# A change to a kernel

A Trainium2 kernel in raw Bass. Each change is traced through the code before it is run; then its result is given, and at the end why.

## The inputs

From the reference program:

~~~python
D_MODEL = 1024
BATCH = 1
SEQ = 256
DEPTH = 1
ATTN_HEADS = 8
ATTN_HEAD_DIM = 64
ATTN_WIDTH = ATTN_HEADS * ATTN_HEAD_DIM
KV_RANK = 256
IDX_HEADS = 8
IDX_DIM = 64
TOPK_MAX = 256
ATTN_QBLOCK = 64
N_BUCKETS = 32
MAX_DISTANCE = 128
SSM_HEADS = 16
SSM_HEAD_DIM = 64
SSM_INNER = SSM_HEADS * SSM_HEAD_DIM
SSM_GROUPS = 2
SSM_STATE = 128
CONV_WIDTH = 4
CONV_CH = SSM_INNER + 2 * SSM_GROUPS * SSM_STATE
SSD_CHUNK = 128
N_EXPERTS = 32
TOP_K = 4
D_EXPERT = D_MODEL
SWIGLU_LIMIT = 7.0
SWIGLU_ALPHA = 1.702
MOE_BLOCK = 128
EPS = 1e-6
SPLIT_SIZES = (ATTN_WIDTH, KV_RANK, IDX_HEADS * IDX_DIM, IDX_DIM, IDX_HEADS, SSM_INNER, CONV_CH, SSM_HEADS, 2 * D_MODEL)
D_IN = sum(SPLIT_SIZES)
DEPTH_2 = 2
D_MIX = D_MODEL
ATTN_WIDTH_2 = D_MIX // 2
ATTN_HEADS_2 = ATTN_WIDTH_2 // ATTN_HEAD_DIM
DILATED_PATTERNS = ((128, 1), (512, 4), (2048, 16))
ROPE_THETA = 10000.0
MLSTM_WIDTH = D_MIX - ATTN_WIDTH_2
MLSTM_HEADS = 4
MLSTM_HEAD_DIM = MLSTM_WIDTH // MLSTM_HEADS
def setup_inputs(seed=0):
    out = dict(first_inputs(seed))
    for name, value in second_inputs(seed + 1).items():
        if name != "x":
            out[name + "_2"] = value
    return out
def setup_inputs(seed=0):
    import zlib
    import numpy as np
    out = dict(_drawn_inputs(seed))
    spreads = {}
    factors = {'kv_norm': 3.515,
     'q_norm': 8.0,
     'k_norm': 7.725,
     'idx_k_ln_w': 4.987,
     'idx_k_ln_b': 6.881,
     'd_skip': 11.408,
     'b_gu': 5.946,
     'b_dn': 5.345,
     'mlstm_conv_b_2': 3.071,
     'ffn_post_g_2': 3.568,
     'conv_b': 4.06,
     'b_router': 3.035,
     'mlstm_head_g_2': 2.694}
    for name, (base, spread) in spreads.items():
        noise = np.random.default_rng([zlib.crc32(name.encode()), seed]).standard_normal(out[name].shape)
        drawn = base * np.exp(spread * noise) if base else spread * noise
        out[name] = __import__('jax').numpy.asarray(drawn.astype(out[name].dtype))
    for name, factor in factors.items():
        out[name] = (out[name] * factor).astype(out[name].dtype)
    return out
~~~

## The kernel

This version passes the check below. Parts that the changes do not touch are left out, as marked.

~~~python
from contextlib import ExitStack
import math
import numpy as np
import concourse.bass as bass
from concourse import mybir
F32 = mybir.dt.float32
I32 = mybir.dt.int32
ACT = mybir.ActivationFunctionType
ALU = mybir.AluOpType
AX = mybir.AxisListType
P = 128
D = 1024
L = 256
KC = D // P
NT = L // P
# ... lines 16 to 19 left out
SH, SG, SN = 16, 2, 128
# ... lines 21 to 23 left out
E, TOP_K, DE = 32, 4, 1024
# ... lines 25 to 31 left out
FF = ((8 * D // 3 + 255) // 256) * 256
FC = FF // P
SLOT = 4096
SLOTS = 4
MOE_SLOTS = 8
TWINS = 2
BANKS = 8
FAR = -3.0e38
NEG = -1.0e30
C_Q, C_KV, C_QI, C_KI = 0, 512, 768, 1280
C_Z, C_XBC, C_DT, C_GATE = 1352, 2376, 3912, 3928
D_IN = C_GATE + 2 * D
class Layout:
    def __init__(self, parts):
        self.at, self.n = {}, 0
        for name, n in parts:
            self.at[name] = (self.n, n)
            self.n += n
# ... lines 50 to 56 stand in the diff
                 ("kv_norm", 2), ("q_norm", 1), ("k_norm", 1), ("ln_w", 1), ("ln_b", 1), ("ssm_norm", KC),
                 ("dt_bias", SH), ("a_log", SH), ("d_skip", SH), ("b_router", E), ("rel_bias", HEADS), ("eps", 1)])
PARAMS2 = Layout([("mix_pre", KC), ("ffn_pre", KC), ("conv_w", 8 * 5), ("conv_b", 8), ("head_g", MH),
                  ("ffn_w", 2 * FC * 3), ("ffn_b", 2 * FC), ("gate_b", 1)])
def constants():
    out = np.zeros((P, CONSTS.n), np.float32)
    def put(name, v):
        a, n = CONSTS.at[name]
        v = np.asarray(v, np.float32)
        out[:v.shape[0], a:a + n] = v.reshape(v.shape[0], n)
    i, j = np.arange(P)[:, None], np.arange(P)[None, :]
    put("ident", i == j)
# ... lines 69 to 74 stand in the diff
    put("causal", np.where(k <= q, 0.0, FAR))
    put("mlstm_mask", np.concatenate([np.where(j >= i, 0.0, NEG), np.zeros((P, P)), np.where(j <= i, 0.0, NEG)], axis=1))
    put("flip", i + j == P - 1)
# ... lines 78 to 91 left out
    pair = np.zeros((P, P))
# ... lines 93 to 97 left out
class Uses:
    def __init__(self, full, free, names, inc=1, base=None, twice=(), first=0):
        n = len(full)
        self.full, self.free, self.inc = full, free, inc
        self.base = list(base or [0] * n)
        self.at = {}
        self.per, self.fills_per, self.filled = [0] * n, [0] * n, {}
        for i, name in enumerate(names):
            assert name not in self.at, name
# ... lines 107 to 113 stand in the diff
    def _value(self, name, it):
        b, u = self.at[name]
        return it * self.per[b] + (self.base[b] + u)
    def empty(self, *name, it=0):
        return self.free[self.at[name][0]], self._value(name, it)
    def ready(self, *name, it=0):
        b = self.at[name][0]
        return self.full[b], it * (self.fills_per[b] * self.inc) + (self.base[b] + self.filled[name]) * self.inc
    def released(self, *name, it=0):
        return self.free[self.at[name][0]], self._value(name, it) + 1
    def fills(self, *name):
        return self.full[self.at[name][0]], self.inc
    def frees(self, *name):
        return self.free[self.at[name][0]], 1
    def after(self, passes=1):
        return [b + passes * p for b, p in zip(self.base, self.fills_per)]
class Steps:
    def __init__(self, eng, sem):
        self.eng, self.sem, self.n = eng, sem, 0
# ... lines 133 to 136 left out
    def restart(self):
# ... lines 138 to 146 stand in the diff
    u += [("dots", 1, g) for g in range(4)] + [("a", 5)] + [("kT", t) for t in range(NT)]
# ... lines 148 to 158 left out
    u += [("ya", 2), ("a", 11)] + [("yT", 1, j) for j in range(2)] + [("ya", 3), ("m", 11)]
    u += [("ys", p) for p in range(4)]
    u += [("x1", 0, 0), ("x1", 0, 1), ("x1", 1, 0), ("nT", 0, 0), ("nT", 0, 1), ("x1", 1, 1), ("nT", 1, 0), ("x1", 1, 2)]
    u += [("rl", 0), ("rl", 1), ("nT", 1, 1), ("nT", 1, 2)]
# ... lines 163 to 170 stand in the diff
    return s
WIN_LAST = [("q", 1), ("qi", 0), ("kw", 1), ("xbc", 1), ("xbc", 3), ("xbc", 5), ("z", 0, 1), ("z", 1, 1)]
# ... lines 173 to 175 left out
QUARTERS = 4
def pair_slots(u):
    return [("gu", u, q, e) for q in range(QUARTERS) for e in range(2)] + [("wd", u, half, e) for half in range(2) for e in range(2)]
PAIR_BANKS = [name for u in range(TWINS) for name in pair_banks(u)]
PAIR_SLOTS = [name for u in range(TWINS) for name in pair_slots(u)]
def layer_banks(l):
    tiles = range(NT)
    u = [("rT", l, j) for j in range(2)] if l == 0 else []
    u += [("aq", l, 0)] + ([("nT", l, 0, 0, j) for j in range(2)] if l == 0 else [])
    u += [("ak", l, 0)] + [("nT", l, 0, 1, j) for j in range(2)]
    u += [("gT", l), ("mqk", l, 0), ("gg", l), ("mqk", l, 1), ("bc", l), ("mqk", l, 2), ("nrT", l), ("mqk", l, 3), ("mt", l)]
    u += [("aq", l, 1), ("mb", l)] + [("rr", l, j) for j in range(4)] + [("ak", l, 1)]
    u += [("qT", l, 0), ("kT", l, 0)] + [("qk", l, i) for i in range(MH)] + [("mv", l, 0), ("qT", l, 1), ("kT", l, 1)]
    u += [("S", l, 0, g) for g in range(4)] + [("mv", l, 1)] + [("S", l, 1, g) for g in range(4)]
    u += [("av", l, 0)] + [("num", l, 0, j) for j in range(4)] + [("av", l, 1)] + [("num", l, 1, j) for j in range(4)]
    u += [("PT", l, 0, j) for j in range(4)] + [("mo", l, 0), ("O", l, 0), ("hT", l, 0)]
    u += [("PT", l, 1, j) for j in range(4)] + [("mo", l, 1), ("hT", l, 1), ("O", l, 1)]
    u += [("mix", l, t, j) for t in tiles for j in range(2)]
    u += [("nT", l, 1, 0, j) for j in range(2)] + [("up", l, 0), ("up", l, 1)] + [("nT", l, 1, 1, j) for j in range(2)]
    u += [("up", l, c) for c in range(2, FC)]
    u += [("down", l, t, j) for t in tiles for j in range(2)]
    if l + 1 < LAYERS:
        u += [("nT", l + 1, 0, 0, j) for j in range(2)]
    return u
# ... lines 200 to 209 left out
def lay_out(i):
# ... lines 211 to 215 left out
    b_ada = np.concatenate([col(i["b_ada"][0, 0:3 * D]), col_pairs(i["b_ada"][0, 3 * D:5 * D]), col(i["b_ada"][0, 5 * D:])], axis=1)
# ... lines 217 to 238 left out
class Arena:
    def __init__(self, ap, at=0):
        self.ap, self.at = ap, at
    def take(self, *dims):
        n = int(np.prod(dims))
        assert self.at + n <= self.ap.shape[1], (self.at, n, self.ap.shape)
        v = self.ap[:, self.at:self.at + n]
        self.at += n
        if len(dims) == 2:
            v = v.rearrange("p (a b) -> p a b", a=dims[0])
        if len(dims) == 3:
            v = v.rearrange("p (a b c) -> p a b c", a=dims[0], b=dims[1])
        return v
def matmul(pe, out, lhsT, rhs, first=True, last=True, **kw):
    return pe.matmul(out, lhsT, rhs, start=first, stop=last, **kw)
# ... lines 254 to 257 left out
class Memory:
    def __init__(self, nc, ctx):
# ... lines 260 to 265 left out
        self.consts, self.params = sb("consts_sb", CONSTS.n), sb("params_sb", PARAMS.n)
        self.mod, self.small, self.route = sb("mod_sb", 48), sb("small", 1024), sb("route", 512)
        self.flag = ctx.enter_context(nc.sbuf_tensor("flag", [P, 1], I32))
        self.work = sb("work", WORK)
# ... lines 270 to 275 left out
        self.psum = ctx.enter_context(nc.psum_tensor("psum", [P, BANKS, 512], F32))
    def K(self, name, rows=P):
        return CONSTS.of(self.consts, name, rows)
    def prm(self, name, rows=P):
        return PARAMS.of(self.params, name, rows)
# ... lines 281 to 283 left out
    def slot(self, i, *dims):
        n = int(np.prod(dims))
        ring, at = (self.ring, i * SLOT) if i < SLOTS else (self.work, WORK - (MOE_SLOTS - i) * SLOT)
        v = ring[:, at:at + n]
        return v.rearrange("p (a b) -> p a b", a=dims[0])
WORK = 26800
PAIRS_OF_HEADS = (0, 1, 4, 5)
class Experts:
    def __init__(self, mem, sem, tag):
# ... lines 293 to 298 left out
        self.down_bias_in = sem("bdn_in" + tag)
# ... lines 300 to 305 stand in the diff
        self.moved = sem("moved" + tag)
        self.step = sem("experts_step" + tag)
        self.mem = mem
        R = Arena(mem.route)
# ... lines 310 to 312 left out
        A = Arena(mem.work)
# ... lines 314 to 322 left out
        assert A.at <= WORK - (MOE_SLOTS - SLOTS) * SLOT
    def load(self, sp, io, S, slot, name, p):
        kind, u, part, e = name
# ... lines 326 to 331 stand in the diff
        sp.dma_start(dst, src.rearrange("a (p k) n -> p (a k) n", p=P)).then_inc(*S.fills(*name))
        sp.nop().then_inc(self.rest_in[part], 16)
    def load_by_halves(self, sp, io, S, slot, names, p, between=None):
        for m in range(2):
            for name in names:
                part, e = name[2:]
                src = io["w_dn"][bass.ds(2 * p + e, 1), part * 512:part * 512 + 512, :].rearrange("a (p m k) n -> m p (a k) n", p=P, m=2)
                sp.dma_start(slot(S.no(name), 4, 1024)[:, 2 * m:2 * m + 2], src[m])\
# ... lines 340 to 345 stand in the diff
            if kind == "gu" and part < QUARTERS - 1:
                return self.quarter_used, (it - turn) * 3 * TWINS + (3 * u + part + 1)
            if kind == "wd" and part == 0:
# ... lines 349 to 352 left out
        for i, name in enumerate(PAIR_SLOTS):
            if i < skip:
                continue
            if i < MOE_SLOTS + 2 and skip:
# ... lines 357 to 359 left out
                continue
            if name[3] == 0:
                earlier = i - MOE_SLOTS
                sp.wait_ge(*last_use(PAIR_SLOTS[earlier], it, int(earlier < 0)))
# ... lines 364 to 369 stand in the diff
        def earlier(name):
# ... lines 371 to 373 left out
        for c in range(4):
            n0 = DE * (c % 2) + 512 * (c // 2)
            pool.dma_start(self.b_gu[32 * c:32 * c + 2, :], io["b_gu"][bass.ds(2 * p, 2), n0:n0 + 512]).then_inc(self.bias_in, 16)
# ... lines 377 to 384 left out
    def pick(self, dve, e2, B=None, it=0, u=0):
# ... lines 386 to 402 left out
    def gather(self, pe, B, psum, pair, it=0, tag=(), banks=(0, 1)):
# ... lines 404 to 426 left out
    def take_gathered(self, act, B, psum, it=0, tag=(), banks=(0, 1)):
# ... lines 428 to 438 left out
    def products(self, pe, mem, B, S, it, u):
        psum, K = mem.psum, mem.K
        columns = (("g", u, 0), ("u", u, 0), ("g", u, 1), ("u", u, 1))
# ... lines 442 to 460 left out
        for q in range(QUARTERS):
            pe.wait_ge(self.rows_ready, it * 4 * TWINS + (4 * u + q + 1))
            ws = []
            for e in range(2):
                pe.wait_ge(*S.ready("gu", u, q, e, it=it))
                ws.append(mem.slot(S.no(("gu", u, q, e)), 2, 2048))
            if q < QUARTERS - 1:
                for k in range(2):
                    for c in range(4):
                        if q == 0 and k == 0:
                            pe.wait_ge(*B.empty(*columns[c], it=it))
# ... lines 472 to 474 left out
                ins.then_inc(self.quarter_used, 1)
# ... lines 476 to 485 stand in the diff
            for i in range(4):
                ins = pe.transpose(psum[:, B.no(("aT", u, half)), i * P:(i + 1) * P],
                                   self.act[:, half].rearrange("p (n k) -> p k n", k=4)[:, i], K("ident"))
# ... lines 489 to 498 left out
        for half in range(2):
# ... lines 500 to 518 left out
        for half in range(2):
# ... lines 520 to 538 left out
        for half in range(2):
# ... lines 540 to 552 left out
    def add_up(self, dve, B, psum, x, it, u):
        for j in range(2):
            dve.wait_ge(*B.ready("dn", u, j, it=it))
            dve.tensor_tensor(self.out[:, j], psum[:, B.no(("dn", u, j))], self.mem.gain[:, j * 512:(j + 1) * 512], ALU.mult)\
               .then_inc(*B.frees("dn", u, j))
        for t in range(NT):
            for j in range(2):
                dve.wait_ge(*B.ready("y", u, t, j, it=it))
                v = x[:, t, j * 512:(j + 1) * 512]
                dve.tensor_tensor(v, v, psum[:, B.no(("y", u, t, j))], ALU.add).then_inc(*B.frees("y", u, t, j))
        dve.wait_ge(*B.released("y", u, NT - 1, 1, it=it))
def first_block(nc, ctx, io, mem):
    sem = lambda n: ctx.enter_context(nc.semaphore(n))
    x, h, psum, mod, gain = mem.x, mem.h, mem.psum, mem.mod, mem.gain
    K, prm, slot = mem.K, mem.prm, mem.slot
    line_one = nc.dram_tensor("bias_line", [1, HEADS * 384], F32, kind="Internal").ap()
    line = nc.dram_tensor("bias_lines", [P, HEADS * 384], F32, kind="Internal").ap()
    bank_full = [sem(f"bank_full{b}") for b in range(BANKS)]
# ... lines 571 to 578 stand in the diff
    params_in = sem("params_in_1")
    small_in = sem("small_in")
# ... lines 581 to 590 stand in the diff
    line_ready, line_out, bias_in = sem("line_ready"), sem("line_out"), sem("bias_in")
    relu_used = sem("relu_used")
# ... lines 593 to 605 left out
    A = Arena(mem.work)
# ... lines 607 to 611 left out
    acc = A.take(3, 512)
# ... lines 613 to 619 left out
    lg_at = A.at
    lg = A.take(HEADS, L)
    keep, score = A.take(NT, L), A.take(NT, L)
    pt_at = A.at
# ... lines 624 to 630 stand in the diff
    top = Arena(mem.work, pt_at + 1024).take(4, L)
    dta_spread = Arena(mem.work, pt_at + 2048).take(NT, P)
    A3 = Arena(mem.work, at)
# ... lines 634 to 644 left out
    SM = Arena(mem.small)
    cond, st, rs = SM.take(KC, 32), SM.take(64), SM.take(64)
    a1, a2 = SM.take(KC), SM.take(KC)
# ... lines 648 to 652 left out
    w_r, brow = SM.take(KC, E), SM.take(1, E)[:, 0]
# ... lines 654 to 656 left out
    ident, ones = K("ident"), K("ones")[:, 0:P]
    def feature_pairs(v):
        return v.rearrange("p (q n k) -> p q k n", q=2, k=2)
    def kpm(ap):
        return ap.rearrange("(k p) n -> p k n", p=P)
    def sync(sp):
        sp.dma_start(mem.params[:, :], io["params"]).then_inc(params_in, 16)
        early = CONSTS.at["ssd_mask"][0]
        sp.dma_start(mem.consts[:, 0:early], io["consts"][:, 0:early]).then_inc(small_in, 16)
        sp.dma_start(x, io["x"].rearrange("(t p) d -> p t d", p=P)).then_inc(x_in, 16)
        order = front_slots()
# ... lines 668 to 675 stand in the diff
        def load(src, *name):
            if order.index(name) >= SLOTS:
                sp.wait_ge(*slot_used(order[order.index(name) - SLOTS]))
            k, n = src.shape[0] // P, src.shape[1]
            sp.dma_start(slot(S.no(name), k, n), kpm(src)).then_inc(*S.fills(*name))
        win = [(C_Q, 512), (C_KV, 512), (C_QI + 256, 328)] + [(C_XBC + 512 * j, 512) for j in range(3)] + \
# ... lines 682 to 693 stand in the diff
                sp.wait_ge(*slot_used(order[order.index(name) - SLOTS]))
                dst = slot(S.no(name), KC, 328 + SH)
                sp.dma_start(dst[:, :, 0:328], kpm(io["w_in"][:, win[2][0]:win[2][0] + 328])).then_inc(*S.fills(*name))
# ... lines 697 to 706 stand in the diff
                load(io["w_in"][:, C_GATE + 512 * j:C_GATE + 512 * j + 512], *name)
            elif kind == "wo":
                load(io["w_attn_o"], *name)
            elif kind == "wso":
# ... lines 711 to 713 left out
        for name in PAIR_SLOTS[0:2]:
            sp.wait_ge(*slot_used(order[order.index(("wout", 0)) - 4 + SP.no(name)]))
# ... lines 716 to 721 left out
        for name in PAIR_SLOTS[6:MOE_SLOTS]:
            sp.wait_ge(*slot_used(("wout", SP.no(name))))
# ... lines 724 to 728 left out
        with sp.If(X.more_rounds(sp)):
# ... lines 730 to 732 left out
            sp.wait_ge(*BP.ready("dn", TWINS - 1, 1, it=ROUNDS * (PAIRS // TWINS) - 1))
        sp.wait_ge(*BP.ready("u", TWINS - 1, 1, it=PAIRS // TWINS - 1))
    def gpsimd(pool):
        pool.memset(cond, 0.0).then_inc(X.zeroed, 1)
        pool.memset(xbc[:, :, 0:3], 0.0).then_inc(X.zeroed, 1)
        pool.memset(dta_spread, 0.0).then_inc(X.zeroed, 1)
# ... lines 739 to 745 stand in the diff
        pool.wait_ge(line_out, 16)
# ... lines 747 to 752 left out
        for l in range(LAYERS):
            n = KC * 16
            pool.dma_start(mem.staged[:, l * PARAMS2.n:(l + 1) * PARAMS2.n], io["params2"][l]).then_inc(mem.staged_in, 16)
            pool.dma_start(mem.staged_gates[:, l * n:(l + 1) * n].rearrange("p (k n) -> p k n", k=KC),
                           kpm(io["w_in_2"][l, :, 3584:3600])).then_inc(mem.staged_in, 16)
# ... lines 758 to 762 left out
        with pool.If(X.more_rounds(pool)):
            with pool.Fori(1, ROUNDS) as r:
                with pool.Fori(0, PAIRS // TWINS) as i:
                    for u in range(TWINS):
                        X.load_biases(pool, io, BP, i * TWINS + u, r * (PAIRS // TWINS) + i, u)
    def tensor(pe, behind):
        pe.wait_ge(params_in, 16)
        pe.wait_ge(small_in, 16)
# ... lines 771 to 788 stand in the diff
            for k in range(KC):
# ... lines 790 to 819 stand in the diff
            return ins
        def by_feature(name, w, c0, rhs=h, kc=KC):
            pe.wait_ge(*B.empty(*name))
            for i in range(2):
                for k in range(kc):
                    ins = matmul(pe, bank(*name)[:, i * L:(i + 1) * L], w[:, k, c0 + i * P:c0 + (i + 1) * P], rhs[:, k],
                                 k == 0, k == kc - 1)
            ins.then_inc(*B.fills(*name))
        def wait_slot(*name):
            pe.wait_ge(*S.ready(*name))
            return slot(S.no(name), KC, 512)
        def transposes(name, blocks):
            pe.wait_ge(*B.empty(*name))
            for i, b in enumerate(blocks):
                ins = pe.transpose(bank(*name)[0:b.shape[1], i * P:(i + 1) * P], b, ident)
            ins.then_inc(*B.fills(*name))
        def first_transposes(i):
# ... lines 837 to 855 stand in the diff
        by_token(("kw",), w, 256, 72 + SH)
        pe.wait_ge(*B.empty("bvec"))
        pe.wait_ge(tables_in, 16)
        matmul(pe, bank("bvec")[0:HEADS, 0:384], prm("rel_bias", BUCKETS), K("bucket", BUCKETS)).then_inc(*B.fills("bvec"))
        def conv_inputs(j):
            w = wait_slot("win", 3 + j)
# ... lines 862 to 1048 left out
        def router(t, ks):
            if 0 in ks:
                pe.wait_ge(*B.empty("rl", t))
            for k in ks:
                if k % 2 == 0:
                    part = [j for j in range(3) if X1_COLS.get((t, j), (0, 0))[0] <= P * k < X1_COLS.get((t, j), (0, 0))[1]][0]
# ... lines 1055 to 1103 left out
    def scalar(act):
        step = Steps(act, act_step)
# ... lines 1106 to 1109 left out
        def take(out, in_, *name, func=ACT.Copy, **kw):
            act.wait_ge(*B.ready(*name))
            act.activation(out, in_, func, **kw).then_inc(*B.frees(*name))
        def bank(*name):
            return psum[:, B.no(name)]
# ... lines 1115 to 1123 left out
        def mean_root(t):
            act.activation(rms[:, t, 0:1], ms[:, t, 1:2], ACT.Sqrt, scale=1.0 / D, bias=ms[:, t, 0:1]).then_inc(var_ready, 1)
        def ada_rows(out, j):
            take(out, bank("a", j), "a", j)
            act.wait_ge(*B.released("a", j))
            act.nop().then_inc(ada_in, 1)
        step(act.activation(rms[:, 0, 0:1], prm("eps"), ACT.Sqrt))
        for t in range(NT):
            act.wait_ge(x_in, 16)
            for j in range(2):
                mean_squares(t, j, z[:, 0, 0:512])
# ... lines 1135 to 1143 stand in the diff
                act.activation(h[:, k], bank("xh", i)[:, c * L:(c + 1) * L], ACT.Identity, scale=a1[:, k:k + 1], bias=mod[:, k:k + 1])\
                    .then_inc(h1_ready[0], 1)
            act.wait_ge(h1_ready[0], i + 2)
            act.nop().then_inc(*B.frees("xh", i))
# ... lines 1148 to 1154 stand in the diff
            take(kw[:, t], bank("kw", t)[:, 0:72 + SH], "kw", t)
# ... lines 1156 to 1176 left out
        for j, dst in enumerate((k_tok, v_tok)):
# ... lines 1178 to 1186 left out
        step(act.activation(dt, dt, ACT.Exp, scale=-1.0))
# ... lines 1188 to 1300 left out
    def vector(dve):
        step = Steps(dve, dve_step)
        TS, TT, STT = dve.tensor_scalar, dve.tensor_tensor, dve.scalar_tensor_tensor
        def bank(*name):
            return psum[:, B.no(name)]
        def two(v, n=2):
            return v.rearrange("p (a b) -> p a b", a=n)
        def take(ins, *name):
            ins.then_inc(*B.frees(*name))
            dve.wait_ge(*B.released(*name))
# ... lines 1311 to 1329 left out
        for t in range(NT):
            dve.wait_ge(var_ready, t + 1)
# ... lines 1332 to 1346 stand in the diff
                TS(h[:, k], bank("xh", i)[:, c * L:(c + 1) * L], a1[:, k:k + 1], mod[:, k:k + 1], ALU.mult, ALU.add)\
                    .then_inc(h1_ready[1], 1)
            dve.wait_ge(h1_ready[1], i + 1)
            dve.nop().then_inc(*B.frees("xh", i))
        for t in range(NT):
            dve.wait_ge(*B.released("q", t))
# ... lines 1353 to 1359 stand in the diff
            dve.wait_ge(*B.released("kw", t))
            step(dve.tensor_reduce(cnt[:, t:t + 1], kw[:, t, 0:64], AX.X, ALU.add))
# ... lines 1362 to 1370 left out
        dve.wait_ge(*B.ready("bvec"))
        dve.tensor_copy(line_sb, bank("bvec")[0:HEADS, 0:384]).then_inc(*B.frees("bvec"))
        dve.wait_ge(*B.released("bvec"))
        dve.nop().then_inc(line_ready, 1)
        for t in range(NT):
            step(TT(dtv[:, t], kw[:, t, 72:72 + SH], prm("dt_bias"), ALU.add))
        signal(STT(out=dt, in0=dtv, scalar=-1.0, in1=dtv, op0=ALU.mult, op1=ALU.max), dt_abs, 1)
# ... lines 1378 to 1409 left out
            step(dve.tensor_tensor_scan(rank, K("ones")[:, 0:n], eq, 0.0, ALU.mult, ALU.add))
# ... lines 1411 to 1413 left out
        for t in range(NT):
# ... lines 1415 to 1430 left out
            causal = two(K("causal"))[:, t, 0:nk]
# ... lines 1432 to 1553 left out
        def norm(t):
# ... lines 1555 to 1614 left out
        dve.nop().then_inc(mem.x_ready, 1)
    return {"sync": sync, "gpsimd": gpsimd, "tensor": tensor, "scalar": scalar, "vector": vector}
def second_block(nc, ctx, io, mem, out):
    sem = lambda n: ctx.enter_context(nc.semaphore(n))
    x, h, psum = mem.x, mem.h, mem.psum
    K, slot = mem.K, mem.slot
    bank_full = [sem(f"bank_full_2_{b}") for b in range(BANKS)]
    bank_free = [sem(f"bank_free_2_{b}") for b in range(BANKS)]
# ... lines 1623 to 1629 stand in the diff
    post_in = [sem("mix_post_in"), sem("ffn_post_in")]
    down_used = sem("down_used")
# ... lines 1632 to 1641 left out
        sem(n) for n in ("tap_ready", "conv2_ready", "gelu_ready", "hid_ready"))
    out_done = sem("out_done")
    ident, ones, flip = K("ident"), K("ones")[:, 0:P], K("flip")
    eps = mem.prm("eps")
    def prm(l, name, rows=P):
        return PARAMS2.of(mem.staged[:, l * PARAMS2.n:(l + 1) * PARAMS2.n], name, rows)
# ... lines 1648 to 1650 left out
    A = Arena(mem.work)
# ... lines 1652 to 1658 left out
    lg_at = A.at
# ... lines 1660 to 1680 left out
    SM = Arena(mem.small)
# ... lines 1682 to 1689 left out
    def half(v, j):
        return v[:, j * 512:(j + 1) * 512]
# ... lines 1692 to 1695 left out
    def bank(*name):
        return psum[:, B.no(name)]
    kinds = ("mix", "down")
    def sync(sp):
        last = {}
# ... lines 1701 to 1709 left out
        for i, name in enumerate(slots):
            kind, l, j = name
# ... lines 1712 to 1715 left out
            if kind == "up":
                dst = slot(S.no(name), KC, 512)
                for part in range(2):
                    src = io["w_up_2"][l, :, part * FF + 256 * j:part * FF + 256 * j + 256]
                    sp.dma_start(dst[:, :, part * 256:part * 256 + 256], src.rearrange("(k p) n -> p k n", p=P)).then_inc(*S.fills(*name))
                continue
            if kind == "down":
                n = min(4, FC - 4 * j)
                src, dst = io["w_down_2"][l, 512 * j:512 * j + n * P, :], slot(S.no(name), n, D)
            else:
                w = io["w_in_2"] if kind == "win" else io["w_out_2"]
                src, dst = w[l, :, 512 * j:512 * j + 512], slot(S.no(name), KC, 512)
# ... lines 1728 to 1733 left out
    def gpsimd(pool):
        step = Steps(pool, pool_step)
# ... lines 1736 to 1739 left out
        def gain_rows(l, s):
            src = bass.AP(tensor=io["post"].tensor, offset=(2 * l + s) * D, ap=[[0, P], [1, D]])
# ... lines 1742 to 1762 left out
    def tensor(pe):
        def empty(*name):
            pe.wait_ge(*B.empty(*name))
        def evicted(*name):
            pe.wait_ge(*B.released(*name))
        def ready(*name):
            pe.wait_ge(*S.ready(*name))
            return slot(S.no(name), KC, 512)
# ... lines 1771 to 1790 left out
        def by_token(kind, l, t, j):
            w = ready("win", l, j)
            token_part((kind, l, t), t, w, range(KC))
        def by_feature(name, w, c0):
            empty(*name)
            for i in range(2):
                for k in range(KC):
                    ins = matmul(pe, bank(*name)[:, i * L:(i + 1) * L], w[:, k, c0 + i * P:c0 + (i + 1) * P], h[:, k],
                                 k == 0, k == KC - 1)
            ins.then_inc(*B.fills(*name))
# ... lines 1801 to 2042 left out
        step = Steps(act, act_step)
        def take(out_, in_, *name, func=ACT.Copy, **kw_):
            act.wait_ge(*B.ready(*name))
            act.activation(out_, in_, func, **kw_).then_inc(*B.frees(*name))
# ... lines 2047 to 2050 left out
        def squares(src, sq, n, j, done=None):
# ... lines 2052 to 2194 left out
    def vector(dve):
        step = Steps(dve, dve_step)
        TS, TT, STT = dve.tensor_scalar, dve.tensor_tensor, dve.scalar_tensor_tensor
        def filled(*name):
            dve.wait_ge(*B.ready(*name))
        def take(ins, *name):
            ins.then_inc(*B.frees(*name))
            dve.wait_ge(*B.released(*name))
# ... lines 2203 to 2256 left out
            step(dve.tensor_tensor_scan(nm_row[0:MH, 0], K("ones", MH), bank("nrT", l)[0:MH, 0:L], 0.0, ALU.mult, ALU.min))
            take(dve.tensor_tensor_scan(nm_row[0:MH, 1], K("ones", MH), bank("nrT", l)[0:MH, L:], 0.0, ALU.mult, ALU.min), "nrT", l)
# ... lines 2259 to 2392 left out
def program(nc, shapes):
    io = {name: nc.dram_tensor(name, shapes[name], F32, kind="ExternalInput").ap() for name in INPUTS}
    out = nc.dram_tensor("out", [L, D], F32, kind="ExternalOutput").ap()
    with ExitStack() as ctx:
        mem = Memory(nc, ctx)
        first = first_block(nc, ctx, io, mem)
# ... lines 2399 to 2427 left out
~~~

## The check

Each version is built for the chip and then run in the instruction-level simulator with its race detector on. The run must end, and the outputs must be finite and agree with the reference within bounds. A version can fail by a data race, a semaphore race, a deadlock, NaN or inf, wrong values, a read of memory that it has not written, or a refusal by the build. The simulator fills memory that was never written with NaN and refuses most reads of bytes that still belong to an earlier tile.

## Change 1, to the kernel above

~~~diff
--- before.py
+++ after.py
@@ -50,7 +50,7 @@
     def of(self, ap, name, rows=P):
         a, n = self.at[name]
         return ap[0:rows, a:a + n]
-CONSTS = Layout([("ident", P), ("tri_le", P), ("tri_ge", P), ("ones", 2 * P), ("ssd_mask", P), ("causal", NT * L),
+CONSTS = Layout([("ident", P), ("tri_le", P), ("tri_ge", P), ("ones", 2 * P), ("halves", 2), ("ssd_mask", P), ("causal", NT * L),
                  ("mlstm_mask", 3 * P), ("flip", P), ("log_count", NT * L), ("cos", NT * 32), ("sin", NT * 32),
                  ("bucket", 384), ("slot_no", CAP), ("pair_row", P), ("stack", 16)])
 PARAMS = Layout([("c", KC), ("norm_mix", KC), ("norm_ffn", KC), ("b_ada", 48), ("conv_w", NX * 4), ("conv_b", NX),
@@ -69,6 +69,7 @@
     put("tri_le", i <= j)
     put("tri_ge", i >= j)
     put("ones", np.ones((P, 2 * P)))
+    put("halves", i % 64 == 32 * np.arange(2)[None, :])
     put("ssd_mask", np.where(i <= j, 0.0, NEG))
     q = np.arange(L).reshape(NT, P).T[:, :, None]
     k = np.arange(L)[None, None, :]
@@ -107,7 +108,7 @@
             b = (first + i) % n
             self.at[name] = (b, self.per[b])
             self.per[b] += 1
-            self.fills_per[b] += 2 if name in twice else 1
+            self.fills_per[b] += twice.get(name, 1) if isinstance(twice, dict) else 2 if name in twice else 1
             self.filled[name] = self.fills_per[b]
     def no(self, name):
         return self.at[name][0]
@@ -138,9 +139,8 @@
         self.eng.sem_clear(self.sem)
         self.n = 0
 def front_banks():
-    u = [("xh", i) for i in range(4)] + [("a", 0), ("mod",)]
-    u += [("q", t) for t in range(NT)] + [("kv", t) for t in range(NT)]
-    u += [("qi", p) for p in range(2)] + [("kw", t) for t in range(NT)] + [("bvec",)]
+    u = [("xh", i) for i in range(4)] + [("a", 0), ("mod", 0)]
+    u += [("q", t) for t in range(NT)] + [("kv",), ("a", 1), ("qi", 1), ("kw", 0), ("mod", 1), ("qi", 0), ("kw", 1), ("bvec",)]
     u += [("xbc", 0), ("xbc", 1), ("a", 4), ("kvT",), ("qT", 0), ("qT", 1), ("kiT",), ("m", 4)]
     u += [("kv_up", s, t) for s in range(2) for t in range(NT)]
     u += [("dots", 0, g) for g in range(4)] + [("xbc", 2), ("xbc", 3)]
@@ -163,8 +163,8 @@
     u += [("cum", t) for t in range(NT)] + [("count",)] + [("hg", j) for j in range(2)]
     return u
 def front_slots():
-    s = [("ada", j) for j in range(4)]
-    s += [("win", 0), ("win", 1), ("win", 2), ("win", 3), ("ada", 4), ("wkv",), ("win", 4), ("ada", 5), ("win", 5)]
+    s = [("ada", 0), ("ada", 1), ("top",), ("ada", 2), ("ada", 3), ("bottom",)]
+    s += [("win", 2), ("win", 3), ("ada", 4), ("wkv",), ("win", 4), ("ada", 5), ("win", 5)]
     s += [("win", 6), ("ada", 6), ("gate", 0), ("win", 7), ("ada", 7), ("ada", 8), ("gate", 1), ("ada", 9), ("gate", 2)]
     s += [("gate", 3), ("ada", 10), ("wo",), ("ada", 11), ("wso", 0), ("wso", 1)]
     s += [("wout", 0), ("wout", 1)]
@@ -300,6 +300,7 @@
         self.down_half = sem("down_half" + tag)
         self.first_eighth = sem("first_eighth" + tag)
         self.rest_in = [sem("rest_in" + tag + str(half)) for half in range(2)]
+        self.quarter_rest = sem("quarter_rest" + tag)
         self.quarter_used = sem("quarter_used" + tag)
         self.zeroed = sem("zeroed" + tag)
         self.weights_in = sem("weights_in" + tag)
@@ -326,6 +327,8 @@
         if kind == "gu":
             src = io["w_gu"][bass.ds(2 * p + e, 1), part * 256:part * 256 + 256, :]
             sp.dma_start(slot(S.no(name), 2, 2048), src.rearrange("a (p k) n -> p (a k) n", p=P)).then_inc(*S.fills(*name))
+            if part == QUARTERS - 1:
+                sp.nop().then_inc(self.quarter_rest, 16)
             return
         dst = slot(S.no(name), 4, 1024)
         src = io["w_dn"][bass.ds(2 * p + e, 1), part * 512:part * 512 + 512, :]
@@ -340,6 +343,12 @@
                     .then_inc(*(S.fills(*name) if m == 0 else (self.rest_in[part], 16)))
             if m == 0 and between is not None:
                 sp.wait_ge(*between)
+    def load_last_quarter(self, sp, io, S, slot, names, p):
+        for k in range(2):
+            for name in names:
+                part, e = name[2:]
+                src = io["w_gu"][bass.ds(2 * p + e, 1), part * 256:part * 256 + 256, :].rearrange("a (p k) n -> k p (a n)", p=P)
+                sp.dma_start(slot(S.no(name), 2, 2048)[:, k], src[k]).then_inc(*(S.fills(*name) if k == 0 else (self.quarter_rest, 16)))
     def load_weights(self, sp, io, S, B, slot, pair, it, skip=0, last=False):
         def last_use(name, it, turn):
             kind, u, part, e = name
@@ -364,6 +373,10 @@
             if last and name[0:3] == ("wd", TWINS - 1, 1):
                 if name[3] == 0:
                     self.load_by_halves(sp, io, S, slot, PAIR_SLOTS[i:i + 2], pair + name[1])
+                continue
+            if last and name[0:3] == ("gu", TWINS - 1, QUARTERS - 1):
+                if name[3] == 0:
+                    self.load_last_quarter(sp, io, S, slot, PAIR_SLOTS[i:i + 2], pair + name[1])
                 continue
             self.load(sp, io, S, slot, name, pair + name[1])
     def load_biases(self, pool, io, B, p, it, u):
@@ -476,10 +489,13 @@
                 if q == 0:
                     weights_and_biases()
             else:
-                for c in range(4):
-                    for k in range(2):
+                for k in range(2):
+                    if k == 1:
+                        pe.wait_ge(self.quarter_rest, it * 32 * TWINS + 32 * (u + 1))
+                    for c in range(4):
                         ins = column(c, q, k, ws)
-                    ins.then_inc(*B.fills(*columns[c]))
+                        if k == 1:
+                            ins.then_inc(*B.fills(*columns[c]))
         def flip(half):
             pe.wait_ge(self.act_ready, it * 2 * TWINS + (2 * u + half + 1))
             pe.wait_ge(*B.empty("aT", u, half, it=it))
@@ -571,8 +587,8 @@
     bank_free = [sem(f"bank_free{b}") for b in range(BANKS)]
     slot_full = [sem(f"slot_full{b}") for b in range(MOE_SLOTS)]
     B = Uses(bank_full, bank_free, front_banks())
-    S = Uses(slot_full[0:SLOTS], slot_full[0:SLOTS], front_slots(), inc=16, twice=[("win", 2)])
-    BP = Uses(bank_full, bank_free, PAIR_BANKS, base=B.after())
+    S = Uses(slot_full[0:SLOTS], slot_full[0:SLOTS], front_slots(), inc=16, twice={("win", 2): 2, ("ada", 0): 4, ("ada", 2): 4, ("ada", 1): 2, ("ada", 3): 2})
+    BP = Uses(bank_full, bank_free, PAIR_BANKS, base=B.after(), first=1)
     SP = Uses(slot_full, slot_full, PAIR_SLOTS, inc=16, base=S.after() + [0] * (MOE_SLOTS - SLOTS), first=2)
     mem.experts_done = BP.ready("dn", TWINS - 1, 1, it=PAIRS // TWINS - 1)
     mem.x_part = lambda t, j: BP.released("y", TWINS - 1, t, j, it=PAIRS // TWINS - 1)
@@ -581,10 +597,11 @@
     tables_in = sem("tables_in")
     act_step, dve_step = sem("act_step"), sem("dve_step")
     cond_ready = sem("cond_ready")
-    ada_done, ada_in, ada_tail = sem("ada_done"), sem("ada_rows_in"), sem("ada_tail_in")
+    ada_done, ada_in, ada_tail = sem("ada_done"), sem("ada_rows_in"), [sem("scale_tail_left_in"), sem("scale_tail_right_in")]
     mod_ready = sem("mod_ready")
     var_ready = sem("var_ready")
     rstd_ready = sem("rstd_ready")
+    q_in, top_used = [sem("q_top_in"), sem("q_bottom_in")], sem("top_used")
     h1_ready = [sem("h1_left"), sem("h1_right")]
     router_in = sem("router_in")
     tok_ready = sem("tok_ready")
@@ -624,7 +641,7 @@
     pt = A.take(16, P)
     A2 = Arena(mem.work, lg_at)
     kvl, ki2, kvT, kw = A2.take(NT, 256), A2.take(NT, P), A2.take(2, L), A2.take(NT, 72 + SH)
-    acc_first = Arena(mem.work, lg_at).take(1, 512)[:, 0]
+    first_rows = (Arena(mem.work, lg_at).take(1, 512)[:, 0], acc[:, 0])
     xh = sig.rearrange("p k t -> p (k t)")[:, 0:NT * D].rearrange("p (t d) -> p t d", t=NT)
     tmp = Arena(mem.work, pt_at).take(2, 512)
     relu = Arena(mem.work, pt_at).take(2, 2, L)
@@ -668,8 +685,10 @@
         def slot_used(name):
             kind, j = name[0], name[-1]
             if kind == "ada":
-                return ada_done, j + 1
-            return B.ready(*{"win": WIN_LAST[j] if kind == "win" else None, "wkv": ("kv_up", 1, 1), "wo": ("ya", 3),
+                return (ada_done, j // 2 + 1) if j in (0, 2) else B.ready("a", j // 2 if j < 4 else j)
+            if kind == "top":
+                return top_used, 1
+            return B.ready(*{"bottom": ("qi", 0),"win": WIN_LAST[j] if kind == "win" else None, "wkv": ("kv_up", 1, 1), "wo": ("ya", 3),
                              "gate": ("ga", 1 + 2 * j) if kind == "gate" else None,
                              "wso": ("ys", 1 + 2 * j) if kind == "wso" else None,
                              "wout": ("x1", 1, 2 * j) if kind == "wout" else None}[kind])
@@ -682,12 +701,29 @@
               [(C_Z + 512 * j, 512) for j in range(2)]
         for name in front_slots():
             kind, j = name[0], name[-1]
-            if kind == "ada" and j < 3:
-                load(io["w_ada"][256 * j:256 * j + 256, 0:2 * D], *name)
-            elif name == ("ada", 3):
-                dst = slot(S.no(name), 2, 2 * D)
-                for k, arrived in enumerate((S.fills(*name), (ada_tail, 16))):
-                    sp.dma_start(dst[:, k], io["w_ada"][768 + k * P:768 + (k + 1) * P, 0:2 * D]).then_inc(*arrived)
+            if kind == "ada" and j < 4:
+                if order.index(name) >= SLOTS:
+                    sp.wait_ge(*slot_used(order[order.index(name) - SLOTS]))
+                part, r0 = j // 2, 512 * (j % 2)
+                dst = slot(S.no(name), 4, 2 * 512).rearrange("p k (s n) -> p k s n", s=2)
+                src = io["w_ada"][r0:r0 + 512, 0:2 * D].rearrange("(k p) (s h n) -> h p k s n", p=P, s=2, h=2)[part]
+                if j % 2 == 0:
+                    for k in range(4):
+                        sp.dma_start(dst[:, k], src[:, k]).then_inc(*S.fills(*name))
+                else:
+                    for k in range(4):
+                        sp.dma_start(dst[:, k], src[:, k]).then_inc(*(S.fills(*name) if k < 2 else (ada_tail[part], 16)))
+            elif kind in ("top", "bottom"):
+                if kind == "bottom":
+                    sp.wait_ge(*slot_used(order[order.index(name) - SLOTS]))
+                r0 = 512 * (kind == "bottom")
+                dst, src = slot(S.no(name), 4, 1024), kpm(io["w_in"][r0:r0 + 512, 0:1024])
+                sp.dma_start(dst[:, :, 0:512], src[:, :, 0:512]).then_inc(q_in[kind == "bottom"], 16)
+                sp.dma_start(dst[:, :, 512:], src[:, :, 512:]).then_inc(*S.fills(*name))
+                if kind == "bottom":
+                    sp.dma_start(mem.consts[:, early:], io["consts"][:, early:]).then_inc(tables_in, 16)
+                    sp.dma_start(w_r.rearrange("p (q k) n -> p q (k n)", k=2),
+                                 io["w_router"].rearrange("(q p k) n -> p q (k n)", p=P, k=2)).then_inc(router_in, 16)
             elif kind == "ada":
                 load(io["w_ada"][:, 512 * j:512 * j + 512], *name)
             elif name == ("win", 2):
@@ -697,10 +733,6 @@
                 sp.dma_start(dst[:, :, 328:], kpm(io["w_in"][:, C_DT:C_DT + SH])).then_inc(*S.fills(*name))
             elif kind == "win":
                 load(io["w_in"][:, win[j][0]:win[j][0] + win[j][1]], *name)
-                if j == 1:
-                    sp.dma_start(mem.consts[:, early:], io["consts"][:, early:]).then_inc(tables_in, 16)
-                    sp.dma_start(w_r.rearrange("p (q k) n -> p q (k n)", k=2),
-                                 io["w_router"].rearrange("(q p k) n -> p q (k n)", p=P, k=2)).then_inc(router_in, 16)
             elif kind == "wkv":
                 load(io["w_kv_up"], *name)
             elif kind == "gate":
@@ -739,7 +771,7 @@
         def bias_rows(part):
             src = bass.AP(tensor=io["b_ada"].tensor, offset=part * D, ap=[[0, P], [1, D]])
             pool.dma_start(gain, src).then_inc(gain_in, 16)
-        pool.wait_ge(*S.ready("win", 0))
+        pool.wait_ge(*S.ready("bottom"))
         bias_rows(2)
         pool.wait_ge(line_ready, 1)
         pool.dma_start(line_one.rearrange("a (h n) -> (a h) n", h=HEADS), line_sb).then_inc(line_out, 16)
@@ -771,18 +803,19 @@
         def bank(*name):
             return psum[:, B.no(name)]
         def ada_first(j):
+            part, r = divmod(j, 2)
             pe.wait_ge(*S.ready("ada", j))
-            w = slot(S.no(("ada", j)), 2, 2 * D)
-            if j == 0:
-                pe.wait_ge(*B.empty("a", 0))
-            for k in range(2):
-                if (j, k) == (3, 1):
-                    first_transposes(3)
-                    pe.wait_ge(ada_tail, 16)
-                for g in range(4):
-                    ins = matmul(pe, bank("a", 0)[32 * g:32 * g + 32], cond[:, 2 * j + k], w[:, k, 512 * g:512 * g + 512],
-                                 (j, k) == (0, 0), (j, k) == (3, 1))
-            ins.then_inc(ada_done, 1)
+            w = slot(S.no(("ada", j)), 8, 512)
+            if r == 0:
+                pe.wait_ge(*B.empty("a", part))
+            for k in range(4):
+                if (r, k) == (1, 2):
+                    pe.wait_ge(ada_tail[part], 32)
+                for s in range(2):
+                    g = 2 * (k % 2) + s
+                    ins = matmul(pe, bank("a", part)[32 * g:32 * g + 32], cond[:, 4 * r + k], w[:, 2 * k + s],
+                                 r == 0 and k < 2, r == 1 and k >= 2)
+            ins.then_inc(*(B.fills("a", part) if r else (ada_done, 1)))
         def ada(j):
             w = wait_slot("ada", j)
             pe.wait_ge(*B.empty("a", j))
@@ -790,30 +823,26 @@
                 g = k % 4
                 ins = matmul(pe, bank("a", j)[32 * g:32 * g + 32], cond[:, k], w[:, k], k < 4, k >= 4)
             ins.then_inc(*B.fills("a", j))
-            pe.wait_ge(*B.ready("a", j))
-            pe.nop().then_inc(ada_done, 1)
-        def sum_first():
-            pe.wait_ge(ada_in, 1)
-            pe.wait_ge(*B.empty("mod"))
+        def sum_first(part):
+            pe.wait_ge(ada_in, part + 1)
+            pe.wait_ge(*B.empty("mod", part))
             for i in range(4):
-                ins = matmul(pe, bank("mod")[:, 4 * i:4 * i + 4], acc_first[:, i * P:(i + 1) * P], ident[:, 0:P:32])
-            ins.then_inc(*B.fills("mod"))
+                ins = matmul(pe, bank("mod", part)[:, 2 * i:2 * i + 2], first_rows[part][:, i * P:(i + 1) * P], K("halves"))
+            ins.then_inc(*B.fills("mod", part))
         def sum_mod(j):
-            pe.wait_ge(ada_in, j - 2)
+            pe.wait_ge(ada_in, j - 1)
             pe.wait_ge(*B.empty("m", j))
             for i in range(4):
                 ins = matmul(pe, bank("m", j)[:, i:i + 1], feature_pairs(acc[:, j % 3])[:, i // 2, i % 2], ones[:, 0:1])
             ins.then_inc(*B.fills("m", j))
         def mod_rows(j):
-            pe.wait_ge(ada_in, j - 2)
+            pe.wait_ge(ada_in, j - 1)
             pe.wait_ge(*B.empty("m", j))
             matmul(pe, bank("m", j), ones, acc[:, j % 3]).then_inc(*B.fills("m", j))
         def by_token(name, w, c0, n, lhs=h, kc=KC):
             for t in range(NT):
                 pe.wait_ge(*B.empty(*name, t))
                 for k in range(kc):
-                    if name == ("q",) and t == 0:
-                        pe.wait_ge(h1_ready[k // 2 % 2], 2 * (k // 4) + k % 2 + 1)
                     ins = matmul(pe, bank(*name, t)[:, 0:n], lhs[:, k, t * P:(t + 1) * P], w[:, k, c0:c0 + n],
                                  k == 0, k == kc - 1)
                 ins.then_inc(*B.fills(*name, t))
@@ -837,19 +866,56 @@
             pe.wait_ge((x1n_left, x1n_right)[i // 2], NT)
             transposes(("xh", i), [xh[:, t, k * P:(k + 1) * P] for k in (2 * i, 2 * i + 1) for t in range(NT)])
         pe.wait_ge(cond_ready, 1)
-        for j in range(2):
-            ada_first(j)
-            first_transposes(j)
+        def q_part(part):
+            w = slot(S.no(("bottom" if part else "top",)), 4, 1024)
+            pe.wait_ge(q_in[part], 16)
+            for t in range(NT):
+                if part == 0:
+                    pe.wait_ge(*B.empty("q", t))
+                for k in range(4):
+                    if t == 0:
+                        pe.wait_ge(h1_ready[k // 2], 2 * part + k % 2 + 1)
+                    ins = matmul(pe, bank("q", t), h[:, 4 * part + k, t * P:(t + 1) * P], w[:, k, 0:512], (part, k) == (0, 0), (part, k) == (1, 3))
+                if part == 1:
+                    ins.then_inc(*B.fills("q", t))
+        def kv_part(part):
+            pe.wait_ge(*S.ready("bottom" if part else "top"))
+            w = slot(S.no(("bottom" if part else "top",)), 4, 1024)
+            if part == 0:
+                pe.wait_ge(*B.empty("kv"))
+            for t in range(NT):
+                for k in range(4):
+                    ins = pe.matmul(bank("kv")[:, t * 256:(t + 1) * 256], h[:, 4 * part + k, t * P:(t + 1) * P], w[:, k, 512:768],
+                                    start=(part, t, k) == (0, 0, 0), stop=(part, k) == (1, 3), skip_group_check=True)
+            if part == 1:
+                ins.then_inc(*B.fills("kv"))
+        def qi_part(part, i):
+            w = slot(S.no(("bottom" if part else "top",)), 4, 1024)
+            if (part, i) == (0, 0):
+                pe.wait_ge(*B.empty("qi", 0))
+            for k in range(4):
+                ins = pe.matmul(bank("qi", 0)[:, i * L:(i + 1) * L], w[:, k, 768 + i * P:768 + (i + 1) * P], h[:, 4 * part + k],
+                                start=(part, i, k) == (0, 0, 0), stop=(part, k) == (1, 3), skip_group_check=True)
+            if i == 1:
+                ins.then_inc(*(B.fills("qi", 0) if part else (top_used, 1)))
+        first_transposes(0)
+        first_transposes(1)
+        ada_first(0)
+        first_transposes(2)
+        first_transposes(3)
+        ada_first(1)
+        sum_first(0)
+        q_part(0)
         ada_first(2)
-        first_transposes(2)
+        kv_part(0)
         ada_first(3)
-        pe.wait_ge(ada_done, 4)
-        pe.nop().then_inc(*B.fills("a", 0))
-        sum_first()
-        by_token(("q",), wait_slot("win", 0), 0, 512)
-        w = wait_slot("win", 1)
-        by_token(("kv",), w, 0, 256)
-        by_feature(("qi", 0), w, 256)
+        qi_part(0, 0)
+        sum_first(1)
+        qi_part(0, 1)
+        q_part(1)
+        kv_part(1)
+        for i in range(2):
+            qi_part(1, i)
         pe.wait_ge(*S.ready("win", 2))
         w = slot(S.no(("win", 2)), KC, 328 + SH)
         by_feature(("qi", 1), w, 0)
@@ -1135,9 +1201,9 @@
             mean_root(t)
             act.wait_ge(rstd_ready, t + 1)
             act.activation(xh[:, t, 0:512], x[:, t, 0:512], ACT.Copy, scale=rms[:, t, 1:2]).then_inc(x1n_left, 1)
-        ada_rows(acc_first, 0)
-        act.wait_ge(mod_ready, 1)
-        for i in (0, 2):
+        for part, i in ((0, 0), (1, 2)):
+            ada_rows(first_rows[part], part)
+            act.wait_ge(mod_ready, part + 1)
             act.wait_ge(*B.ready("xh", i))
             for c in range(2):
                 k = 2 * i + c
@@ -1148,7 +1214,9 @@
         for t in range(NT):
             take(q_tok[:, t], bank("q", t), "q", t)
         for t in range(NT):
-            take(kvl[:, t], bank("kv", t)[:, 0:256], "kv", t)
+            act.wait_ge(*B.ready("kv"))
+            ins = act.activation(kvl[:, t], bank("kv")[:, t * 256:(t + 1) * 256], ACT.Copy)
+        ins.then_inc(*B.frees("kv"))
         take(qiT[:, 0:2], two(bank("qi", 0)), "qi", 0)
         take(qiT[:, 2:4], two(bank("qi", 1)), "qi", 1)
         for t in range(NT):
@@ -1332,15 +1400,15 @@
             signal(dve.reciprocal(rms[:, t, 1:2], rms[:, t, 0:1]), rstd_ready, t + 1)
             TS(xh[:, t, 512:], x[:, t, 512:], rms[:, t, 1:2], None, ALU.mult).then_inc(x1n_right, 1)
         dve.wait_ge(params_in, 16)
-        dve.wait_ge(*B.ready("mod"))
-        by_chunk = lambda v: v.rearrange("p (a b) -> p a b", a=4)
-        take(TT(by_chunk(mod[:, 0:16]), bank("mod")[:, 0:16].rearrange("p (b a) -> p a b", a=4), by_chunk(prm("b_ada")[:, 0:16]),
-                ALU.add), "mod")
         def scale_columns(a, norm, base):
-            step(STT(out=a, in0=mod[:, base:base + KC], scalar=1.0, in1=norm, op0=ALU.add, op1=ALU.mult))
-        scale_columns(a1, prm("norm_mix"), 8)
-        dve.nop().then_inc(mod_ready, 1)
-        for i in (1, 3):
+            step(STT(out=a, in0=mod[:, base:base + a.shape[1]], scalar=1.0, in1=norm, op0=ALU.add, op1=ALU.mult))
+        for part, i in ((0, 1), (1, 3)):
+            half = lambda v: v[:, 0:2 * KC].rearrange("p (s h n) -> p s h n", s=2, h=2)[:, :, part]
+            cols = slice(4 * part, 4 * part + 4)
+            dve.wait_ge(*B.ready("mod", part))
+            take(TT(half(mod), bank("mod", part)[:, 0:8].rearrange("p (n s) -> p s n", s=2), half(prm("b_ada")), ALU.add), "mod", part)
+            scale_columns(a1[:, cols], prm("norm_mix")[:, cols], 8 + 4 * part)
+            dve.nop().then_inc(mod_ready, 1)
             dve.wait_ge(*B.ready("xh", i))
             for c in range(2):
                 k = 2 * i + c
@@ -1353,7 +1421,7 @@
             step(TT(tmp[:, 0], q_tok[:, t], q_tok[:, t], ALU.mult))
             step(dve.tensor_reduce(st[:, 8 * t:8 * t + 8], two(tmp[:, 0], 8), AX.X, ALU.add))
         for t in range(NT):
-            dve.wait_ge(*B.released("kv", t))
+            dve.wait_ge(*B.released("kv"))
             step(TT(tmp[:, 0, 0:256], kvl[:, t], kvl[:, t], ALU.mult))
             step(dve.tensor_reduce(st[:, 16 + t:17 + t], tmp[:, 0, 0:256], AX.X, ALU.add))
         for t in range(NT):
@@ -1623,7 +1691,7 @@
     slot_full = [sem(f"slot_full_2_{b}") for b in range(SLOTS)]
     LL = range(LAYERS)
     slots = [name for l in LL for name in layer_slots(l)]
-    B = Uses(bank_full, bank_free, [name for l in LL for name in layer_banks(l)], first=BANKS - 1)
+    B = Uses(bank_full, bank_free, [name for l in LL for name in layer_banks(l)])
     S = Uses(slot_full, slot_full, slots, inc=16, twice=[("up", l, j) for l in LL for j in range(FC // 2)], first=2)
     act_step, dve_step, pool_step = sem("act_step_2"), sem("dve_step_2"), sem("pool_step_2")
     pads_ready = sem("pads_ready")
~~~

### Trace

1. Hunks in order.
- `CONSTS` gains `halves` (2 columns, before `ssd_mask`). `twice` may be a dict.
- `front_banks` goes from 15 early names to 16: `("kv",)` is one bank, `("a",1)` and two `mod` names appear.
- `front_slots` gets `top`/`bottom` for `win 0`/`win 1`.
- The experts get `quarter_rest` and a split last quarter.
- `BP` goes to first=1, and second-block `B` to first=0.
- `ada_tail` and `q_in` become pairs, and `top_used` is new. `first_rows` adds `acc[:, 0]`.
- SP gets new loads and a new `slot_used`. The Pool wait moves to `bottom`.
- PE gets split `ada_first`, `sum_first`, `q_part`, `kv_part` and `qi_part`.
- ACT and DVE work in two parts.

2. Constants. `early` is the start of `ssd_mask`, so `halves` arrives under `small_in`, which PE awaits before any matmul. `i % 64 == 32*c` is one at rows 0, 64 (c=0) and 32, 96 (c=1). Growth is 8 bytes a partition.

3. Banks by hand. xh0–3 take 0–3, a0 4, mod0 5, q0 6, q1 7. Then kv 0, a1 1, qi1 2, kw0 3, mod1 4, qi0 5, kw1 6, bvec 7, and xbc0 0. Does PE visit each bank in list order? Bank 1 sees xh1 then a1, bank 4 a0 then mod1, bank 5 mod0 then qi0, and bank 6 q0 then kw1. The issue order agrees. Everything after is rotated by one, and `first=1` and `first=0` (was 7) apply that rotation to the later lists, so their relative order stands. Hidden lines that might use literal banks cannot be judged.

4. Slots. ada0 0, ada1 1, top 2, ada2 3, ada3 0, bottom 1, win2 2, win3 3: eight names before and after. Slot 0's first wait is 4·16=64, matching four DMAs on `S.fills`. ada3 adds two, giving 96. Slot 1 is 32 after ada1's k=0,1, and bottom makes 48. The other two pieces go to `ada_tail[part]`, awaited at 32 before k=2. Each threshold needs every increment issued so far on its semaphore, so early partial counts from another DMA cannot meet it. `SP`'s base takes `S.after()`, which counts these fills.

5. Slot reuse. ada3 waits `ada_done` 1, incremented by `ada_first(0)`'s last matmul. bottom waits `B.ready("a",0)`, after `ada_first(1)` consumed slot 1, tail included. win2 waits `top_used`, incremented by `qi_part(0,1)`, the last reader of `top`. win3 waits `ada_done` 2, ada4 waits a1, and wkv waits qi0, after `qi_part(1,1)`. The Trainium skill's page on TensorE says matmuls complete in program order, so one increment on the last covers the readers before it.

6. Deadlock? PE sends a0. ACT copies it and raises `ada_in` to 1, `sum_first(0)` fills bank 5, DVE raises `mod_ready` to 1, and ACT and DVE write h[0–3] and free xh0, xh1. `q_part(0)` then runs; `ada_first(2)` needs bank 1 (xh1 freed) and slot 3, which has no prior wait. kv needs bank 0 (xh0 freed). ada3 is loaded after `ada_done` 1. `sum_first(1)` needs `ada_in` 2 and bank 4, freed by ACT's copy of a0. `qi_part(0,0)` needs only mod0 freed. The second part repeats with `mod_ready` 2, and SP never waits on something behind its own next load.

7. h waits. `h1_ready[k // 2]` at `2*part + k%2 + 1`: part 0 gives 1, 2 on each side, part 1 gives 3, 4. ACT writes k=0,1 then 4,5; DVE 2,3 then 6,7. `kv_part` and `qi_part` follow `q_part` of the same part on PE, so the removed wait in `by_token` is replaced.

8. Arithmetic of `ada_first`. Rows r0+128k+p pair with `cond[:, 4r+k]`. Weights sit at 2k+s. g=2(k%2)+s, so k=0,2 share g=s, and start fires once per g (r=0, k<2), stop at r=1, k≥2. `halves` sums g=s and g=s+2 into column 2i+s. DVE reads `(n s)` as s,n and writes mod columns 4·part.. and 8+4·part.., the old layout. `scale_columns` reads mod[8+4·part:+4] into the matching `a1` columns. ACT, still reading columns 0,1, does not meet DVE's writes at 4–7 and 12–15.

9. Shared accumulation banks. kv and qi0 hold two groups, with start only on (0,0,0). Does the second group add to stale xh or mod data? The skill's PSUM page says `first_mm` clears the bits of the whole 2 KiB bank in the written quadrants, and a later matmul without it overwrites where the bit is clear. M=128 writes all four quadrants, so the second half starts by overwriting. Interleaved work (ada3, sum_first(1)) uses banks 1 and 4.

10. `first_rows`. Row 0 shares bytes with `kvl`: PE reads it in `sum_first(0)`, and ACT writes `kvl` after kv is full, later in PE order. Row 1 is `acc[:, 0]`, next due at j=6 (6%3=0), after a6. The two early `ada_rows` raise `ada_in` to 2, so j=4 gives 3 = j−1, as the new waits demand.

11. The kv eviction puts one increment on the second ACTIVATE. Is the first done too? ScalarE is strict FIFO. `add_up` ends with one wait on the last `y` before the next twin rewrites all four parts of x, so the passing design already draws completion of a run from its last instruction, on DVE. That supports the ACT case without proving it; a mild risk remains.

12. Columns. `top`/`bottom` are w_in columns 0:1024: q 0–511, kv 512–767, qi 768–1023. win2 starts at C_QI+256=1024. `q_in` covers the first half, `S.ready` the second, awaited in `kv_part` before qi. The table and router loads still happen, after `bottom`.

13. Last quarter. Ordinary loads add 16 per expert by a nop, 32 per twin, so the target it·64+32(u+1) is met while `S.ready` guards the data. On the last pass u=1 puts k=0 on the slot and k=1 on `quarter_rest`. Could u=1's DMA satisfy u=0's wait? SP executes u=0's nops before issuing it. k=1 matmuls stand behind 64(it+1). The fill of each column moves to k==1. The preload of slots 6 and 7 is in left-out lines; if it goes through `load`, the count holds. `(a n)` merges a unit dimension as `(a k)` already does.

14. Weighing. Five more semaphores cannot be totalled from the printed lines. No printed line yields a fault. The riskiest new accesses are the shared kv bank, closed by the bank-wide clear, and the single kv free, partly supported by step 11. The forecast is a pass.

Verdict before the run: it passes the check (chance of passing: 79 in 100).

### Result

The version passed the check.

## Why change 1 passed

A near version failed with a semaphore race:

~~~text
SemaphoreRace: SP (I-72) increments semaphore 134:ada_tail_in from 32 to 48 and is not ordered after PE (I-1170)'s wait for it >= 32, which can be met by SP (I-61) (incremented it to 16), SP (I-62) (incremented it to 32) and also by SP (I-62) (incremented it to 32) and this update: on hardware the wait may pass after either.
~~~

From that version to this one (the hunks that bear on the fault; one other is left out):

~~~diff
--- before.py
+++ after.py
@@ -598,9 +598,9 @@
     act_step, dve_step = sem("act_step"), sem("dve_step")
     cond_ready = sem("cond_ready")
-    ada_done, ada_in, ada_tail = sem("ada_done"), sem("ada_rows_in"), sem("ada_tail_in")
+    ada_done, ada_in, ada_tail = sem("ada_done"), sem("ada_rows_in"), [sem("scale_tail_left_in"), sem("scale_tail_right_in")]
     mod_ready = sem("mod_ready")
     var_ready = sem("var_ready")
     rstd_ready = sem("rstd_ready")
-    q_in, top_used = sem("q_columns_in"), sem("top_used")
+    q_in, top_used = [sem("q_top_in"), sem("q_bottom_in")], sem("top_used")
     h1_ready = [sem("h1_left"), sem("h1_right")]
     router_in = sem("router_in")
@@ -713,5 +713,5 @@
                 else:
                     for k in range(4):
-                        sp.dma_start(dst[:, k], src[:, k]).then_inc(*(S.fills(*name) if k < 2 else (ada_tail, 16)))
+                        sp.dma_start(dst[:, k], src[:, k]).then_inc(*(S.fills(*name) if k < 2 else (ada_tail[part], 16)))
             elif kind in ("top", "bottom"):
                 if kind == "bottom":
@@ -719,5 +719,5 @@
                 r0 = 512 * (kind == "bottom")
                 dst, src = slot(S.no(name), 4, 1024), kpm(io["w_in"][r0:r0 + 512, 0:1024])
-                sp.dma_start(dst[:, :, 0:512], src[:, :, 0:512]).then_inc(q_in, 16)
+                sp.dma_start(dst[:, :, 0:512], src[:, :, 0:512]).then_inc(q_in[kind == "bottom"], 16)
                 sp.dma_start(dst[:, :, 512:], src[:, :, 512:]).then_inc(*S.fills(*name))
                 if kind == "bottom":
@@ -811,5 +811,5 @@
             for k in range(4):
                 if (r, k) == (1, 2):
-                    pe.wait_ge(ada_tail, 32 * (part + 1))
+                    pe.wait_ge(ada_tail[part], 32)
                 for s in range(2):
                     g = 2 * (k % 2) + s
@@ -869,5 +869,5 @@
         def q_part(part):
             w = slot(S.no(("bottom" if part else "top",)), 4, 1024)
-            pe.wait_ge(q_in, 16 * (part + 1))
+            pe.wait_ge(q_in[part], 16)
             for t in range(NT):
                 if part == 0:
~~~

The riskiest place is the tail of `ada_first`. `("ada", 3)` is gated only by `ada_done` 1, which `ada_first(0)` raises before PE reaches its tail wait in `ada_first(1)`. The tail DMAs of `ada 3` can therefore be in flight together with those of `ada 1`.

The near version sent all four to one `ada_tail` and waited `32 * (part + 1)`. The message shows exactly this: an SP increment from 32 to 48 is not ordered after PE's wait for 32, which earlier increments or that update may meet. The Trainium skill's DMA page states why it matters: each engine posts its own increments, so a later DMA's early counts can fill an earlier one's total. PE could then multiply weights of `ada 1` not yet landed.

Here `ada_tail[part]` receives only two DMAs, so `pe.wait_ge(ada_tail[part], 32)` needs all of both and nothing else can add.

`q_in` has the same shape. `bottom` waits for `B.ready("a", 0)`, which precedes PE's wait in `q_part(0)`, so one shared semaphore would likely race too; the message does not name it (not run separately). `q_in[part]` closes it.

The shared slot semaphores stay safe: `ada 3` starts after PE's wait for 64 on slot 0, and `bottom` after its wait for 32 on slot 1.

On a chip. No chip run of this version is shown, and a pass in the simulator leaves that open.

The trace in hindsight. The forecast was right. Step 4 decided it: "Each threshold needs every increment issued so far on its semaphore", with the tails awaited at 32 of 32. Step 5 adds the gates that keep the slot counts exact. Neither says that `ada 3` can be in flight during `ada 1`'s tail wait, the overlap that makes the split necessary. Two steps misname things: step 1 says that `q_in` becomes a pair, though the change adds it new as one, and step 13's "slots 6 and 7" are positions in `PAIR_SLOTS`, whose names sit in slots 0 and 1 because `SP` has `first=2`. Step 11 inferred the first kv copy's completion from another engine's idiom; the pass settles it for the checker only. Steps 3, 13 and 14 leaned on left-out lines (possible literal banks, the preload of `PAIR_SLOTS[6:MOE_SLOTS]`, the semaphore total); the pass shows that none of them broke the build or the run.

To carry over. When one load is split into several DMAs with a counted wait on the tail, check whether the next load's DMAs can start before that wait passes; if they can, and their increments are not ordered after the increments that the wait counts either, give the two separate semaphores or start the next load only behind that wait.
